# A change to a kernel

A Trainium2 kernel in raw Bass. Each change is traced through the code before it is run; then its result is given, and at the end why.

## The inputs

From the reference program:

~~~python
D_MODEL = 1024
BATCH = 1
SEQ = 128
DEPTH = 2
DEC_BATCH = 1
DEC_SEQ = 256
PAST_LEN = 128
GRID_W = 64
CHUNK = 128
QBLOCK = 128
WINDOW = 128
ROPE_THETA = 10000.0
EPS = 1e-6
NEG_INF = -1e30
A_WIDTH = 512
A_GROUPS = 4
A_GDIM = A_WIDTH // A_GROUPS
B_HEADS = 8
B_KV_HEADS = 2
B_GROUP = B_HEADS // B_KV_HEADS
B_HEAD_DIM = 64
B_WIDTH = B_HEADS * B_HEAD_DIM
B_SCALE = B_HEAD_DIM ** -0.5
EVEN_IN = 2 * A_WIDTH + B_WIDTH + 2 * B_KV_HEADS * B_HEAD_DIM
EVEN_SPLIT = (A_WIDTH, 2 * A_WIDTH, 2 * A_WIDTH + B_WIDTH, 2 * A_WIDTH + B_WIDTH + B_KV_HEADS * B_HEAD_DIM)
C_HEADS = 16
C_Q_LORA = 384
C_KV_LORA = 256
C_NOPE = 64
C_ROPE = 32
C_QK = C_NOPE + C_ROPE
C_V = 64
C_SCALE = C_QK ** -0.5
ODD_IN = C_Q_LORA + C_KV_LORA + C_ROPE
N_GROUPS = 4
EXPERTS_PER_GROUP = 8
N_EXPERTS = N_GROUPS * EXPERTS_PER_GROUP
TOP_K = 2
D_EXPERT = 256
kernel_name = "hybrid_diffusion_prefix_trunk_step"
f32 = jnp.float32
~~~

The reference program's inputs, by name, type and shape:

~~~text
x_prompt: float32 [1, 128, 1024]
x_sample: float32 [1, 256, 1024]
cache_l0_k: float32 [1, 128, 2, 64]
cache_l0_v: float32 [1, 128, 2, 64]
cache_l1_ckv: float32 [1, 128, 256]
cache_l1_kpe: float32 [1, 128, 32]
c: float32 [1, 1024]
c_ctx: float32 [1024]
l0_g_norm1: float32 [1024]
l0_g_norm2: float32 [1024]
l0_w_ada: float32 [1024, 6144]
l0_b_ada: float32 [6144]
l0_w_in: float32 [1024, 1792]
l0_g_vnorm: float32 [512]
l0_w_s: float32 [4, 128, 128]
l0_b_s: float32 [4, 128]
l0_g_q: float32 [64]
l0_g_k: float32 [64]
l0_sink: float32 [8]
l0_w_o: float32 [1024, 1024]
l0_w_rg: float32 [1024, 4]
l0_b_rg: float32 [4]
l0_w_re: float32 [1024, 32]
l0_b_re: float32 [32]
l0_w1: float32 [32, 1024, 256]
l0_w3: float32 [32, 1024, 256]
l0_w2: float32 [32, 256, 1024]
l1_g_norm1: float32 [1024]
l1_g_norm2: float32 [1024]
l1_w_ada: float32 [1024, 6144]
l1_b_ada: float32 [6144]
l1_w_in: float32 [1024, 672]
l1_g_qa: float32 [384]
l1_w_uq: float32 [384, 1536]
l1_g_kva: float32 [256]
l1_w_ukv: float32 [256, 2048]
l1_g_q: float32 [96]
l1_g_k: float32 [96]
l1_w_o: float32 [1024, 1024]
l1_w_rg: float32 [1024, 4]
l1_b_rg: float32 [4]
l1_w_re: float32 [1024, 32]
l1_b_re: float32 [32]
l1_w1: float32 [32, 1024, 256]
l1_w3: float32 [32, 1024, 256]
l1_w2: float32 [32, 256, 1024]
~~~

## The kernel

This version passes the check below. Parts that the changes do not touch are left out, as marked.

~~~python
import math
from contextlib import ExitStack
import numpy as np
import concourse.bass as bass
from concourse import mybir
P = 128
D = 1024
KD = D // P
NT = 3
N_LAYERS = 2
EPS = 1e-6
NEG = -1e30
# ... lines 13 to 28 left out
NE = NG * EPG
# ... lines 30 to 45 left out
HEAD = 20
EARLY = (4, 5)
OVER_GROUP = HEAD - len(EARLY)
# ... lines 49 to 51 left out
LOOPED = HEAD // 4 - 1
def group(e):
    return e if e < EARLY[0] else e - 2 if e < HEAD else e - 1
# ... lines 55 to 61 left out
PAIRS = NE // 2
# ... lines 63 to 80 left out
    both = np.stack([x["c_ctx"].reshape(P, KD), x["c"].reshape(P, KD)], 1).reshape(P, 2 * KD)
# ... lines 82 to 126 left out
SEMS = """cond_in x_in con_in late_in rows_in ov_turns_sp ov_turns_pool v_out cache_in ring_full0 ring_full1 ring_full2 ring_full3 ring_full4 ring_full5
# ... lines 128 to 135 left out
 route_ready rows_ready h2_out idx_in_psum idx_ready xg_in0 xg_in1 gathered xT_ready silu_ready hh_ready hhT_in_psum
# ... lines 137 to 139 left out
def trunk(nc, A, O, Y, M, H, X):
# ... lines 141 to 143 left out
    with ctx:
        S = {name: ctx.enter_context(nc.semaphore(name)) for name in SEMS}
# ... lines 146 to 173 left out
        toki = sb("slot_tokens", PAIRS, dt=i32)
        ov_rows = sb("overflow_rows", 2, dt=i32)
        ps = ctx.enter_context(nc.psum_tensor("psum", [P, 8, 512], f32))
# ... lines 177 to 240 left out
        def pair(t, k):
# ... lines 242 to 299 left out
        def _(sp):
# ... lines 301 to 343 left out
            def block_of(e):
                return e // 2 + e % 2 * PAIRS
            def load_experts(l):
# ... lines 347 to 380 left out
                with sp.Fori(2, HEAD // 4 - 1) as i:
                    for u in range(4):
                        for n in range(3):
                            sp.wait_ge(S["up_done" if n < 2 else "down_done"], i * 4 + (l * NE + u - 1))
                            load_expert(l, i * 2 + ((u + 2) // 2 + u % 2 * PAIRS), u, n).then_inc(arrives(u, n), 16)
                for e in range(HEAD - 2, HEAD):
# ... lines 387 to 392 left out
                for e in range(HEAD, NE):
# ... lines 394 to 396 left out
            def overflow(l):
                sp.wait_ge(S["route_ready"], l + 1)
                count = sp.value_load(ovi[0:1, l, 15:16], min_val=0, max_val=OVER)
                sp.wait_ge(S["up_done"], l * NE + HEAD - 3)
                sp.wait_ge(S["down_done"], l * NE + HEAD - 3)
# ... lines 402 to 421 left out
            def load_pairs(l):
                for buf in range(2):
                    sp.wait_ge(S[f"y_out{buf}"], 16 * (l + 1) * PAIRS)
                for t in range(NT):
                    for k in range(2):
                        sp.dma_start(pair(t, k), Y[(k * NT + t) * P:(k * NT + t + 1) * P, :]).then_inc(S[f"pair_rows{t}"], 16)
# ... lines 428 to 477 left out
        def _(pe):
# ... lines 479 to 611 left out
                for t in range(NT):
                    last = nc.tensor.matmul(ps[0:SLOTS, 7, 8:10], rows_over[:, t, :], ov_numbers[:, t, :],
                                            start=t == 0, stop=t == NT - 1)
                return last
            def transpose_overflow():
                for k in range(KD):
                    last = nc.tensor.transpose(ps[:, k // 4, k % 4 * P:(k % 4 + 1) * P], xg_over[:, k * P:(k + 1) * P], ident)
                return last
            def up(par, mine, w1, w3):
                for k in range(KD):
                    for n, w in enumerate((w1, w3)):
                        last = nc.tensor.matmul(ps[64 * n:64 * n + 64, 2 + par, 0:DE], mine[:, k, :],
                                                part(w, k * DE, DE), start=k == 0, stop=k == KD - 1)
                return last
            def transpose_hh():
                for k in range(2):
                    last = nc.tensor.transpose(ps[:, 4, k * P:(k + 1) * P], hh[:, k * P:(k + 1) * P], ident)
                return last
            def down(par, w2):
                for k in range(2):
                    for n in range(2):
                        last = nc.tensor.matmul(ps[64 * n:64 * n + 64, 5 + par, :], hhT[:, par, k, :],
                                                part(w2, k * D + n * 512, 512),
                                                start=k == 0, stop=k == 1)
                return last
            def experts(l):
                base = l * NE
                def slot(g, n):
                    return (S_MOE[l] + 3 * g + n) % RING
                def matrix(g, n):
                    return early[g[0]][n] if isinstance(g, tuple) else ring[:, slot(g, n), :]
                def filled(g, n, i):
                    if isinstance(g, tuple):
                        if g[0] == EARLY[0]:
                            pe.wait_ge(S["early_in"], 48 * (l + 1))
                        else:
                            pe.wait_ge(S["early2_in"], 64 * (l + 1))
                    else:
                        pe.wait_ge(ring_full[slot(g, n)], i * 16 + 16 * ((U_MOE[l] + 3 * g + n) // RING + 1))
                def step(e, u, g, i, pair=None, ahead=True):
                    par = u % 2
                    pe.wait_ge(S["xT_ready"], e + (base + 2 - par))
                    for n in range(2):
                        filled(g, n, i)
                    up(par, xT[:, u // 2, :, par * SLOTS:(par + 1) * SLOTS], matrix(g, 0), matrix(g, 1)).then_inc(S["up_done"], 1)
                    if not ahead:
                        return
                    if par == 0:
                        pe.wait_ge(S["rows_ready"], pair + (l * PAIRS + 3))
                        slot_tokens(u // 2)
                    else:
                        buf = (u + 1) // 2 % 2
                        pe.wait_ge(S[f"xg_in{buf}"], pair * 8 + 16 * l * (7 + buf) + (16 if u == 1 else 8))
                        transpose_rows(buf)
                def down_step(e, u, g, i):
                    pe.wait_ge(S["hhT_ready"], e + (base + 1))
                    filled(g, 2, i)
                    pe.wait_ge(S["y_evac"], e + (base + 1))
                    down(u % 2, matrix(g, 2)).then_inc(S["down_done"], 1)
                def rest(e):
                    pe.wait_ge(S["hh_ready"], e + (base + 1))
                    transpose_hh().then_inc(S["hhT_in_psum"], 1)
                def place(e):
                    return e % 4, (e,) if e in EARLY else group(e) % 4, group(e) // 4
                pe.wait_ge(S["rows_ready"], l * PAIRS + 1)
                gather(0)
                pe.wait_ge(S["rows_ready"], l * PAIRS + 2)
                slot_tokens(0)
                slot_tokens(1)
                gather(1)
                step(0, *place(0), pair=0)
                rest(0)
                for e in range(1, EARLY[1] + 2):
                    step(e, *place(e), pair=e // 2)
                    down_step(e - 1, *place(e - 1))
                    rest(e)
                with pe.Fori(1, LOOPED) as i:
                    for u in range(4):
                        e = i * 4 + (u + 3)
                        step(e, (u + 3) % 4, (u + 1) % 4, i + (u + 1) // 4, pair=i * 2 + (u + 3) // 2)
# ... lines 692 to 701 stand in the diff
                overflow(l)
                for e in range(HEAD, NE):
                    step(e, *place(e), pair=e // 2, ahead=e + (4 if e % 2 == 0 else 1) < NE)
                    if e > HEAD:
                        down_step(e - 1, *place(e - 1))
                    rest(e)
                down_step(NE - 1, *place(NE - 1))
            def over_matrix(l, n):
                return ring[:, (S_MOE[l] + 3 * (OVER_GROUP % 4) + n) % RING, :]
            def overflow(l):
                pe.wait_ge(S["route_ready"], l + 1)
                count = pe.value_load(ovi[0:1, l, 15:16], min_val=0, max_val=OVER)
                pe.wait_ge(S[f"ov_dve_steps{l}"], 2)
                def one(b):
                    if not isinstance(b, int):
                        pe.wait_ge(S[f"ov_dve_steps{l}"], b * 4 + 1)
                        overflow_tokens().then_inc(S[f"ov_pe_steps{l}"], 1)
                    pe.wait_ge(S[f"ov_x{l}"], b * 16 + 16)
                    transpose_overflow().then_inc(S[f"ov_pe_steps{l}"], 1)
                    pe.wait_ge(S[f"ov_dve_steps{l}"], b * 4 + 3)
                    pe.wait_ge(S[f"ov_w{l}"], b * 48 + 48)
                    up(0, xT_over, over_matrix(l, 0), over_matrix(l, 1)).then_inc(S[f"ov_pe_steps{l}"], 1)
                    pe.wait_ge(S[f"ov_dve_steps{l}"], b * 4 + 4)
                    transpose_hh().then_inc(S[f"ov_pe_steps{l}"], 1)
                    pe.wait_ge(S[f"ov_act_steps{l}"], b * 3 + 2)
                    down(0, over_matrix(l, 2)).then_inc(S[f"ov_pe_steps{l}"], 1)
                with pe.If(count > 0):
                    one(0)
                pe.end_ifs()
                with pe.If(count > 1):
                    with pe.Fori(1, OVER) as b:
                        with pe.If(b < count):
                            one(b)
                        pe.end_ifs()
                pe.end_ifs()
            def router(l):
                def logits(t):
                    wait_hT(2 * l + 1, t + 1)
                    for k in range(KD):
                        last = nc.tensor.matmul(ps[:, LOGITS_BANK[l], t * 36:(t + 1) * 36], h2T[:, t % 2, k, :],
                                                wr[:, l, k, :], start=k == 0, stop=k == KD - 1)
                    last.then_inc(S["logits_in_psum"], 1)
                logits(0)
                logits(1)
                transpose_h(2 * l + 1, hp, 2)
                logits(2)
                if l == 0:
                    transpose_modulation(1, 5)
                pe.wait_ge(S["picks_ready"], l + 1)
                nc.tensor.matmul(ps[:, 7, 0:4 * NE], con[:, C_TRI:C_TRI + P], picks, start=True, stop=False)
                for s in range(NT):
                    last = nc.tensor.matmul(ps[:, 7, (s + 1) * NE:4 * NE], ones[:, :], picks[:, 0:(NT - s) * NE],
                                            start=False, stop=s == NT - 1)
                last.then_inc(S["rank_in_psum"], 1)
            for n in range(KD // 2):
                ada_unit(0, n)
            pe.wait_ge(S["con_in"], 16)
            for t in range(NT):
                transpose_h(0, h3, t)
            for n in range(KD // 2, KD):
                ada_unit(0, n)
            transpose_modulation(0, 7)
            def modulated(k):
                pe.wait_ge(S["mod_dve"], k // 2 + 1)
                if k % 2:
                    pe.wait_ge(S["mod_act"], k // 2 + 1)
            def mix(t):
                if t == 0:
                    pe.wait_ge(S["kc_ready"], 1)
                pe.wait_ge(S["v_ready"], t + 1)
                if t:
                    pe.wait_ge(S["a_ready"], t)
                for g in range(A_GROUPS):
                    last = nc.tensor.matmul(ps[:, 6, g * P:(g + 1) * P], wsT[:, g, :],
                                            va[:, t, g * P:(g + 1) * P], start=True, stop=True)
                last.then_inc(S["mixed_in_psum"], 1)
            def project0(first, width, columns, signal):
                for k in range(KD):
                    if first == U_WIN_QK and k in (3, 5, 7):
                        mix(k // 2 - 1)
                    unit = first + k // 2
                    arrived(unit)
                    if first == U_WIN_UV:
                        modulated(k)
                    for t in range(NT):
                        for n, (c0, c1) in enumerate(columns):
                            at = k % 2 * width
                            last = nc.tensor.matmul(ps[:, 2 * t + n, 0:c1 - c0], hT[:, t, k, :],
                                                    ring[:, unit % RING, at + c0:at + c1],
                                                    start=k == 0, stop=k == KD - 1)
                    if k % 2:
                        last.then_inc(S["units_used"], 1)
            project0(U_WIN_UV, UV, ((0, 512), (512, 1024)), None)
            pe.wait_ge(S["late_in"], LATE * 16)
            for g in range(A_GROUPS):
                last = nc.tensor.transpose(ps[:, 6, g * P:(g + 1) * P], ws[:, g, :], ident)
# ... lines 798 to 1029 left out
        def _(act):
# ... lines 1031 to 1109 left out
            def experts(l):
# ... lines 1111 to 1131 left out
                with act.Fori(1, LOOPED) as i:
# ... lines 1133 to 1137 left out
                for e in range(4 * LOOPED + 1, NE):
                    gate(e, e)
                    if e != HEAD:
                        take_out(e - 1, (e - 1) % 4, (e - 1) // 4)
                    evac_hh(e, e)
                    if e == HEAD - 1:
# ... lines 1144 to 1167 left out
            def scale_pair(l, t):
                act.wait_ge(S[f"pair_rows{t}"], 32 * (l + 1))
                nc.scalar.activation(pair(t, 0), pair(t, 0), ACT.Identity, scale=gates[:, t, 0:1]).then_inc(S["pair_scaled"], 1)
# ... lines 1171 to 1362 left out
        def _(dve):
# ... lines 1364 to 1497 left out
            def one_hot_block(b, done):
                block = slice(b, b + 1) if isinstance(b, int) else bass.ds(b, 1)
                column = slice(NE + b, NE + b + 1) if isinstance(b, int) else bass.ds(b + NE, 1)
                V.tensor_copy(ov_numbers[:, :, 1:2], ov_row_numbers[:, :, block])
                return V.tensor_tensor(rows_over, over(slot_number, 1, [P, NT, SLOTS]),
                                       slotm[:, :, column].to_broadcast([P, NT, SLOTS]), ALU.is_equal)\
                    .then_inc(done, 1)
            def one_hot(j, buf):
# ... lines 1506 to 1508 left out
                for h in range(2):
                    column = j + h * PAIRS
# ... lines 1511 to 1577 left out
                link(V.tensor_copy(scan[0][:, 16:], nover))
                for n in range(5):
                    src = scan[n % 2]
                    link(V.tensor_tensor(scan[(n + 1) % 2][:, 16:], src[:, 16:], src[:, 16 - 2 ** n:16 + NE - 2 ** n], ALU.add))
                link(V.tensor_tensor(ofs, scan[1][:, 16:], nover, ALU.subtract))
            def route_tokens(l):
                link(V.scalar_tensor_tensor(out=first_row, in0=ofs, scalar=-1.0, in1=pri, op0=ALU.add, op1=ALU.add))
                link(V.tensor_tensor(blk, blk, over(first_row, 1, [P, NT, NE]), ALU.mult))
                link(V.tensor_tensor(blk, blk, jumps, ALU.add))
                link(V.tensor_tensor(blk, blk, over(iota[:, 0:NE], 1, [P, NT, NE]), ALU.add))
                for k in range(2):
                    V.tensor_tensor(key, pick2[k], blk, ALU.mult)
                    link(V.tensor_tensor(le, pick2[k], mod, ALU.mult))
                    V.tensor_reduce(blks[:, k, :], key, AX, ALU.add)
                    link(V.tensor_reduce(mods[:, k, :], le, AX, ALU.add))
                link(V.tensor_scalar(mods, mods, 1.0, None, ALU.add))
            def route_overflow(l):
                for k in range(2):
                    dst = slotm[:, :, NE:] if k == 0 else hit
                    link(V.tensor_tensor(dst, over(iota[:, NE:NB], 1, [P, NT, OVER + 1]),
                                         over(blks[:, k, :], 2, [P, NT, OVER + 1]), ALU.is_equal))
                    if k:
                        link(V.scalar_tensor_tensor(out=ov_row_numbers, in0=hit, scalar=float(RESULT_ROWS),
                                                    in1=over(con[:, C_ROW:C_ROW + NT], 2, [P, NT, OVER + 1]),
                                                    op0=ALU.mult, op1=ALU.add))
                    link(V.tensor_tensor(dst, dst, over(mods[:, k, :], 2, [P, NT, OVER + 1]), ALU.mult))
                link(V.tensor_tensor(slotm[:, :, NE:], slotm[:, :, NE:], hit, ALU.add))
                o1, n1 = ofs[0:1, :], scan[1][0:1, 16:]
                bi = over(iota[0:1, 0:OVER], 2, [1, OVER, NE])
                V.tensor_tensor(obs[0:1], over(o1, 1, [1, OVER, NE]), bi, ALU.is_le)
                link(V.tensor_tensor(obs2[0:1], over(n1, 1, [1, OVER, NE]), bi, ALU.is_gt))
                link(V.tensor_tensor(obs[0:1], obs[0:1], obs2[0:1], ALU.mult))
                link(V.tensor_tensor(obs[0:1], obs[0:1], over(iota[0:1, 0:NE], 1, [1, OVER, NE]), ALU.mult))
                link(V.tensor_reduce(obe[0:1], obs[0:1], AX, ALU.add))
                link(V.tensor_copy(ovi[0:1, l, 0:OVER], obe[0:1]))
                V.tensor_copy(ovi[0:1, l, 15:16], n1[:, NE - 1:NE]).then_inc(S["route_ready"], 1)
            def route_gates(l):
                dve.wait_ge(S["gexp_out"], l + 1)
                link(V.tensor_reduce(pg, gexp, AX, ALU.add))
                dve.wait_ge(S["eexp_out"], l + 1)
                V.reciprocal(pg, pg)
                link(V.tensor_scalar(wk[:, :, 0], e21, 1.0, None, ALU.add))
                link(V.reciprocal(wk[:, :, 0], wk[:, :, 0]))
                link(V.tensor_tensor(wk[:, :, 1], e21, wk[:, :, 0], ALU.mult))
                link(V.tensor_tensor(gates[:, :, :], wk, over(pg, 2, [P, NT, 2]), ALU.mult))
            def experts(l):
                base = l * NE
                def take_rows(half, buf, count):
                    dve.wait_ge(S["gathered"], count)
                    part = slice(half * (KD // 2), (half + 1) * (KD // 2))
                    V.tensor_copy(xT[:, buf, part, :], ps[:, half, :].rearrange("p (k s) -> p k s", s=P))\
                        .then_inc(S["xT_ready"], 1)
                def take_tokens(j, buf):
                    dve.wait_ge(S["idx_in_psum"], l * PAIRS + 2 if isinstance(j, int) and j < 2 else j + (l * PAIRS + 1))
                    for h in range(2):
                        block = j + h * PAIRS
                        block = slice(block, block + 1) if isinstance(j, int) else bass.ds(block, 1)
                        found = ps[h * SLOTS:(h + 1) * SLOTS, 7, 4 * buf + h:4 * buf + h + 1]
                        for n in range(2):
                            V.tensor_scalar(rowi[n * SLOTS:(n + 1) * SLOTS, block], found, float(NOWHERE + n), None, ALU.add)
                    column = slice(j, j + 1) if isinstance(j, int) else bass.ds(j, 1)
                    V.tensor_scalar(toki[:, column], ps[:, 7, 4 * buf + 2:4 * buf + 3], float(NOWHERE), None, ALU.add)\
                        .then_inc(S["idx_ready"], 1)
                def product(e, u):
                    dve.wait_ge(S["silu_ready"], e + (base + 1))
                    V.tensor_tensor(hh[64:128, :], silu, ps[64:128, 2 + u % 2, 0:DE], ALU.mult)\
                        .then_inc(S["hh_ready"], 1)
                def ahead(e, j, u):
                    if u % 2 == 0:
                        take_tokens(j + 2, u // 2)
                        one_hot(j + 3, (u // 2 + 1) % 2)
                    else:
                        for half in range(2):
                            take_rows(half, (u // 2 + 1) % 2, e + (base + 2 + half))
                link(V.memset(hh[0:64, :], 0.0))
                take_rows(0, 0, base + 1)
                take_tokens(0, 0)
                take_tokens(1, 1)
                take_rows(1, 0, base + 2)
                one_hot(2, 0)
# ... lines 1658 to 1670 stand in the diff
                    for u in range(4):
                        product(i * 4 + u, u)
                        ahead(i * 4 + u, i * 2 + u // 2, u)
                for e in range(4 * LOOPED, NE):
                    if e == HEAD:
                        overflow(l)
                    product(e, e % 4)
                    j = e // 2
                    if e % 2 == 0:
                        if j + 2 < PAIRS:
                            take_tokens(j + 2, j % 2)
                        if j + 3 < PAIRS:
                            one_hot(j + 3, (j + 1) % 2)
# ... lines 1684 to 1693 stand in the diff
                    V.tensor_scalar(ov_rows[n * SLOTS:(n + 1) * SLOTS, 1:2], ps[0:SLOTS, 7, 9:10], float(NOWHERE + n), None, ALU.add)
                V.tensor_scalar(ov_rows[0:SLOTS, 0:1], ps[0:SLOTS, 7, 8:9], float(NOWHERE), None, ALU.add)\
                    .then_inc(S[f"ov_dve_steps{l}"], 1)
            def overflow(l):
                dve.wait_ge(S["route_ready"], l + 1)
                count = dve.value_load(ovi[0:1, l, 15:16], min_val=0, max_val=OVER)
                dve.wait_ge(S["xT_ready"], l * NE + HEAD + 2)
                def one(b):
                    if not isinstance(b, int):
                        one_hot_block(b, S[f"ov_dve_steps{l}"])
                        overflow_rows(l, b)
                    dve.wait_ge(S[f"ov_pe_steps{l}"], b * 5 + 2)
                    for half in range(2):
                        last = V.tensor_copy(xT_over[:, half * 4:half * 4 + 4, :],
                                             ps[:, half, :].rearrange("p (k s) -> p k s", s=P)[:, :, 0:SLOTS])
                    last.then_inc(S[f"ov_dve_steps{l}"], 1)
                    dve.wait_ge(S[f"ov_act_steps{l}"], b * 3 + 1)
                    V.tensor_tensor(hh[64:128, :], silu, ps[64:128, 2, 0:DE], ALU.mult).then_inc(S[f"ov_dve_steps{l}"], 1)
                    dve.wait_ge(S[f"ov_pe_steps{l}"], b * 5 + 5)
                    dve.sem_inc(S[f"ov_free{l}"], 1)
                with dve.If(count > 0):
                    one(0)
                dve.end_ifs()
                with dve.If(count > 1):
                    with dve.Fori(1, OVER) as b:
                        with dve.If(b < count):
                            dve.wait_ge(S[f"ov_out{l}"], b * 16)
                            one(b)
                        dve.end_ifs()
                dve.end_ifs()
                dve.sem_inc(S["ov_passed"], 1)
            def combine(l, t):
                dve.wait_ge(S[f"pair_rows{t}"], 32 * (l + 1))
                p0, p1 = pair(t, 0), pair(t, 1)
                dve.wait_ge(S["pair_scaled"], 3 * l + t + 1)
                link(V.scalar_tensor_tensor(out=p0, in0=p1, scalar=gates[:, t, 1:2], in1=p0,
                                            op0=ALU.mult, op1=ALU.add))
                dve.wait_ge(S["g2_in"], 32 * (l + 1))
                link(V.tensor_tensor(p0, p0, G[:, cond_of(t), :], ALU.mult))
                dve.wait_ge(S["x_back"], 48 * (l + 1))
                V.tensor_tensor(x[:, t, :], x[:, t, :], p0, ALU.add).then_inc(S["x_updated"], 1)
                dve.wait_ge(S["x_updated"], 6 * l + 4 + t)
            V.memset(scT[:, :, :], 0.0)
            V.memset(eps[:, :], EPS)
            V.memset(ones[:, :], 1.0).then_inc(S["tiles_cleared"], 1)
            def mixed():
                for t in range(NT):
                    dve.wait_ge(S["mixed_in_psum"], t + 1)
                    for g in range(A_GROUPS):
                        part = slice(g * P, (g + 1) * P)
                        last = V.scalar_tensor_tensor(out=cat0[:, t, part], in0=ps[:, 6, part],
                                                      scalar=bsT[:, g:g + 1], in1=ua[:, t, part],
                                                      op0=ALU.add, op1=ALU.mult)
                    last.then_inc(S["a_ready"], 1)
            for t in range(NT):
                norm(0, t)
            for t in range(NT):
                evac_h(0, hT, t)
            dve.wait_ge(S["hT_act"], NT)
            modulation(0, 0)
            modulation_columns(0, 7)
            dve.wait_ge(S["mod_ready"], 1)
            for k in range(0, KD, 2):
                V.tensor_scalar(hT[:, 0, k, :], hT[:, 0, k, :], scale(0, 0, k), shift(0, 0, k), ALU.mult, ALU.add)
                V.tensor_scalar(hT[:, 1:3, k, :], hT[:, 1:3, k, :], scale(0, 1, k), shift(0, 1, k), ALU.mult, ALU.add)\
                    .then_inc(S["mod_dve"], 1)
            dve.wait_ge(S["late_in"], LATE * 16)
            for t in range(NT):
                dve.wait_ge(S["v_in"], t + 1)
                link(V.bn_stats(ss[:, 40:46], va[:, t, :]))
                link(V.bn_aggr(ss[:, 46 + 2 * t:48 + 2 * t], ss[:, 40:46]))
            V.tensor_copy(ss[:, 32:35], ss[:, 47:53:2]).then_inc(S["var_ready"], 1)
            dve.wait_ge(S["var_roots"], 1)
            link(V.reciprocal(ss[:, 60:63], ss[:, 36:39]))
            for t in range(NT):
                v = va[:, t, :]
                link(V.tensor_scalar(v, v, ss[:, 46 + 2 * t:47 + 2 * t], ss[:, 60 + t:61 + t],
                                     ALU.subtract, ALU.mult))
                V.tensor_tensor(v, v, gvn[:, :], ALU.mult).then_inc(S["v_ready"], 1)
            modulation(0, 1)
# ... lines 1774 to 2027 left out
        def _(pool):
# ... lines 2029 to 2036 left out
            def fetch_tokens(l, j):
                buf = j % 2
                pool.wait_ge(S["idx_ready"], l * PAIRS + j + 1)
# ... lines 2040 to 2044 left out
            def put_rows(l, e):
                block = e // 2 + e % 2 * PAIRS
# ... lines 2047 to 2050 left out
            def fetch_overflow(l, b):
                pool.wait_ge(S[f"ov_dve_steps{l}"], b * 4 + 2)
# ... lines 2053 to 2077 left out
            for l in range(N_LAYERS):
# ... lines 2079 to 2101 left out
                for e in range(NE):
                    if e % 2 == 0 and e // 2 + 2 < PAIRS:
                        fetch_tokens(l, e // 2 + 2)
                    if e == HEAD - 2:
                        fetch_overflow(l, 0)
                    put_rows(l, e)
                    if e == HEAD - 1:
# ... lines 2109 to 2139 left out
~~~

## The check

Each version is built for the chip and then run in the instruction-level simulator with its race detector on. The run must end, and the outputs must be finite and agree with the reference within bounds. A version can fail by a data race, a semaphore race, a deadlock, NaN or inf, wrong values, a read of memory that it has not written, or a refusal by the build. The simulator fills memory that was never written with NaN and refuses most reads of bytes that still belong to an earlier tile. The race detector takes semaphore waits and drains, with what follows from them, as order. Queue order serves between TensorE's matmuls and transposes, except in the row-tile case below; on another engine it does not order a compute instruction's write after an earlier compute instruction's read, whatever the distance. It also counts as data races, when nothing orders them, two engines on one PSUM bank and 32-partition quadrant, reads included; two matmuls from different row tiles of one tiling mode into one bank and quadrant; and two Pool instructions in which different Q7 cores both read or both write the same 16 partitions, the cores being counted from each operand's start partition. A wait on an engine's compute instruction covers its earlier compute instructions. Most reads of SBUF or PSUM bytes last written under another tensor's name are refused, padding included.

## Change 1, to the kernel above

~~~diff
--- before.py
+++ after.py
@@ -692,10 +692,11 @@
                         down_step(i * 4 + (u + 2), (u + 2) % 4, u, i)
                         rest(e)
                 for e in range(4 * LOOPED + 3, HEAD):
-                    step(e, *place(e), pair=e // 2)
                     if e == HEAD - 1:
+                        pe.wait_ge(S["idx_ready"], l * PAIRS + HEAD // 2 + 2)
                         pe.wait_ge(S[f"ov_dve_steps{l}"], 1)
                         overflow_tokens().then_inc(S[f"ov_pe_steps{l}"], 1)
+                    step(e, *place(e), pair=e // 2)
                     down_step(e - 1, *place(e - 1))
                     rest(e)
                 down_step(HEAD - 1, *place(HEAD - 1))
@@ -1658,13 +1659,10 @@
                 route_blocks(l)
                 product(0, 0)
                 ahead(0, 0, 0)
-                route_tokens(l)
                 product(1, 1)
                 ahead(1, 0, 1)
-                route_overflow(l)
                 product(2, 2)
                 ahead(2, 1, 2)
-                route_gates(l)
                 product(3, 3)
                 ahead(3, 1, 3)
                 with dve.Fori(1, LOOPED) as i:
@@ -1684,10 +1682,15 @@
                     elif j + 1 < PAIRS:
                         for half in range(2):
                             take_rows(half, (j + 1) % 2, e + (base + 2 + half))
+                    if e == 4 * LOOPED:
+                        route_tokens(l)
+                    if e == HEAD - 3:
+                        route_overflow(l)
+                        one_hot_block(0, S[f"ov_dve_steps{l}"])
                     if e == HEAD - 2:
-                        one_hot_block(0, S[f"ov_dve_steps{l}"])
-                    if e == HEAD - 1:
                         overflow_rows(l, 0)
+                    if e == HEAD:
+                        route_gates(l)
             def overflow_rows(l, b):
                 dve.wait_ge(S[f"ov_pe_steps{l}"], b * 5 + 1)
                 for n in range(2):
~~~

### Trace

1. Hunks in order.
 - PE `experts`: at e = 19, `overflow_tokens()` (bank 7, columns 8:10, partitions 0:SLOTS) moves ahead of `step(19)`, with a new wait on `idx_ready`.
 - DVE, first experts: `route_tokens`, `route_overflow`, `route_gates` leave the places after `ahead` for u = 0, 1, 2. They touch `blks`, `mods`, `slotm[:, :, NE:]`, `ov_row_numbers`, `ovi`, `gates` and `route_ready`.
 - DVE tail loop: `route_tokens` runs at e = 16, `route_overflow` and `one_hot_block(0)` at 17, `overflow_rows(l, 0)` at 18 (was 19), `route_gates` at 20.

2. PE range: 4*LOOPED+3 = 19, so the loop runs once, e = 19. The preceding Fori ends at i = 3, u = 3, that is `step(18)`, `down_step(17)`, `rest(18)`. The new wait is `idx_ready >= l*16 + 12`.
 `take_tokens` increments once per j. The twelfth is j = 11, issued at e = 18 by `take_tokens(j + 2, j % 2)` with j = 9. It waits for `idx_in_psum >= l*16 + 12`. Two calls precede `step(0)`, and `step(0)` to `step(18)` make ten more `slot_tokens` calls, so `step(18)` supplies the twelfth. The constant matches.

3. Can this cycle? DVE at e = 18 runs `product(18)`, `take_tokens(11)`, `one_hot(12)`, then blocks in `overflow_rows` on `ov_pe_steps >= 1`. PE meets that before `step(19)`, needing only `take_tokens(11)` and the block from e = 17. `rest(18)` needs `product(18)`, also earlier. `step(19)` needs `xT_ready >= base + 20`: 2 at the start plus 2 for each odd e through 17 gives 20. `rest(19)` needs `product(19)`, which DVE reaches after `overflow_rows`. No cycle among PE and DVE.

4. Do the other engines join one? Pool at e = 18 has done `put_rows(17)`; `fetch_overflow` waits for `ov_dve_steps >= 2`, now supplied with fewer predecessors than before.
 SP waits for `route_ready` in `overflow`, now raised at DVE e = 17. That needs expert 17's weights. The Fori's last trip, i = 3, u = 3, loads block 6 + 2 + PAIRS, expert 17. The call site is left out. However, PE reaches `overflow(l)` only after `step(19)`, so the passing program's overflow loads belong after expert 19's load. DVE needs nothing from SP's overflow before raising the semaphore.

5. Bank 7 collision: does `overflow_tokens` overlap a DVE read? With the block moved to e = 17, `ov_dve_steps >= 1` no longer covers the reads of `take_tokens(11)`. The inserted `idx_ready` wait does, since its increment sits on the last of those reads.
 In the other direction, DVE reads columns 8:10 while PE runs `step(19)`. That step writes bank 3 (`2 + par`), and its odd branch runs `transpose_rows`, whose results DVE takes from banks 0 and 1. `rest` writes 4 and `down` writes 5 and 6. The next `slot_tokens` is in `step(20)`, behind `pe.wait_ge(S[f"ov_dve_steps{l}"], 2)`. Closed.
 `start=True` clears bank-7 bits on the written quadrants, but no printed accumulation group is open there.

6. Inputs of the moved block: `ov_numbers` copies `ov_row_numbers`, and `rows_over` reads `slotm[:, :, NE:NE+1]`. Both are written in `route_overflow`, each write under `link`, before `one_hot_block`. The Trainium skill's Vector engine page warns that consecutive DVE operations do not make a read-after-write safe. `link`'s body is left out, but all these producers use it and retain their internal order. The increment on the last operation covers the preceding copy for PE.

7. Are the routing temporaries intact at e = 16 to 20? The printed operations between do not touch `blk`, `ofs`, `scan`, `pick2`, `mod`, `gexp` or `e21`. Allocation lines are left out, so overlap of storage cannot be checked.
 `fetch_overflow` may also start before `step(19)`; its destination is named `xg_over`, separate from the rows of `transpose_rows`, though its allocation is not printed.

8. Removed blocks took their internal waits with them. `product(1)` still waits for `silu_ready`, behind `up(1)`, which PE issues after `rest(0)`'s transposes. `one_hot(4, 0)` follows `take_tokens(3, 1)`, whose `idx_in_psum` wait covers the use of `one_hot(2, 0)`. The Fori uses the same printed sequence without routing between, and those named waits order it.

9. Late `gates`: ACT's `scale_pair` waits only for `pair_rows{t}`. SP issues those loads after all `y_out`, hence after expert 31's down projection, which depends on `product(31)`. DVE issues that after `route_gates`, so its `hh_ready` increment covers the gate write. `combine` comes after the same loads. `route_ready` is raised at 17, and DVE's own overflow is at 20. Its `xT_ready >= l*32 + 22` is met by e = 19.

10. No fault is met in the printed lines. The riskiest new access is the PE write to bank 7 ahead of `step(19)`; `pe.wait_ge(S["idx_ready"], l * PAIRS + HEAD // 2 + 2)` closes it. The remaining doubt is storage overlap or a hidden wait. The forecast is a pass.

Verdict before the run: it passes the check (chance of passing: 84 in 100).

### Result

The version failed with a data race.

~~~text
PsumBankConflict: PSUM bank conflict (core 0): PE WRITE(psum) and the earlier DVE READ(psum) both use PSUM bank 0, partitions 0-31, and nothing orders them: the earlier instruction is DVE instruction #431 and engine PE is only synchronized with DVE instructions through #430.
Prior Instruction I-6601 : DVE TensorCopy wait:S[gathered]>=21 out=[dt.float32@scratch_set+6656:[[10240, 128], [1, 512]]] in=[dt.float32@psum_set:[[4096, 128], [1, 512]]]  update:S[xT_ready]++1
Current Instruction I-2135 :  PE Matmult wait:S[ov_x0]>=16 out=[dt.float32@psum_set:[[4096, 128], [1, 128]]] in=[dt.float32@constants_set:[[1259, 128], [1, 128]], dt.float32@scratch_set:[[10240, 128], [1, 128]]] start_tensor_calc=True stop_tensor_calc=True is_transpose=True tile_size=(128, 128) tile_position=(0, 0) 
~~~

## Trying a fix

The message pairs PE's bank 0 transpose, waiting for `ov_x0` at least 16, with DVE's earlier copy waiting for `gathered` at least 21. The former is `transpose_overflow`; the latter is `take_rows(0, ...)` at l = 0, e = 19, since 19 + 2 + 0 = 21. Previously `overflow_rows(l, 0)` followed that copy, so `ov_dve_steps{l}` at 2 covered it. Change 1 moved the call to `e == HEAD - 2`, so the count reaches 2 first. PE's wait in `rest(19)` covers only `product(19)`. PE needs a wait covering both e = 19 copies, because bank 1 has the same gap. `xT_ready` then stands at `l * NE + HEAD + 2`: two initial copies plus two for each odd expert through 19. Waiting in PE's `overflow` keeps the early tokens and rows.

~~~diff
--- before.py
+++ after.py
@@ -714,4 +714,5 @@
                 count = pe.value_load(ovi[0:1, l, 15:16], min_val=0, max_val=OVER)
                 pe.wait_ge(S[f"ov_dve_steps{l}"], 2)
+                pe.wait_ge(S["xT_ready"], l * NE + HEAD + 2)
                 def one(b):
                     if not isinstance(b, int):
~~~

The wait covers the reads of banks 0 and 1 before `transpose_overflow` writes either. It cannot close a cycle: `step(19)` has already issued the transposes those copies need, and DVE performs them before its own `overflow`. The next `xT_ready` increments need `transpose_rows` from `step(21)`, after this wait. The count equals the one `step(20)` already needs. The remaining risk is a hidden storage overlap involving late `route_gates` or the earlier overflow fetch, so a pass is likely but not certain. Chance of passing: 87 in 100.

The patched version passed the check.

The run confirms the diagnosed gap: one added wait clears the message and the check passes; the patched version was not run on a chip. The patch cures the fault and keeps every move of change 1. With no overflow, `step(20)` asks for the same count next, so the wait adds no order there. The wait could also stand in `one(0)`, before `transpose_overflow()`. The pass does not prove each moved routing block alone.

## Why change 1 failed

The deciding rule, given by the check and the Trainium skill's PSUM page, is that two engines on one bank and quadrant need an order.

A chip is exposed too: that page measures error 1004 and wrong reads when such accesses overlap, and a late read would copy overflow rows into `xT`. No run on a chip is shown.

The trace in hindsight. Step 5 fell short, though what it says of bank 7 holds. It noted that `transpose_rows` fills "banks 0 and 1" for DVE, then named only the bank 7 write behind `ov_dve_steps` >= 2 and wrote "Closed". Step 4 also said the count was "now supplied with fewer predecessors than before", but asked only about deadlock, not about what PE had relied on those predecessors for.

No step visited `transpose_overflow`, whose `ps[:, k // 4, ...]` is printed. Listing the DVE reads passed over by the earlier signal would have exposed the gap. Step 9 even quoted DVE's own wait for `l*32 + 22` without noticing that PE had none ahead of its overflow writes; `step(19)` itself waits only for 20 at l = 0.

Step 10's riskiest access was thus the wrong one, and its statement that no fault is met in the printed lines was false. The counts in steps 2 and 3 hold, and the patched version leaves them as they were.

To carry over. When the instruction that raises a semaphore moves earlier on its engine, list the accesses it has moved ahead of. For every engine that waits on that count, directly or through another engine, check whether each later access that conflicts with one of them, in SBUF or on the same PSUM bank and quadrant, still has another order.
